# A change to a kernel

A Trainium2 kernel in raw Bass. Each change is traced through the code before it is run; then its result is given, and at the end why.

## The inputs

From the reference program:

~~~python
D_MODEL = 1024
BATCH = 1
SEQ = 512
DEPTH = 1
HGRN_KDIM = 128
HGRN_VDIM = 128
HGRN_HEADS = D_MODEL // HGRN_KDIM
HGRN_WIDTH = HGRN_HEADS * HGRN_KDIM
GLA_CHUNK = 64
SG_CHUNK = 128
SG_GROUP_CH = 128
SG_GROUPS = D_MODEL // SG_GROUP_CH
SG_WIDTH = SG_GROUPS * SG_GROUP_CH
IN_SPLITS = (HGRN_WIDTH, HGRN_WIDTH, HGRN_WIDTH, HGRN_WIDTH, HGRN_WIDTH,
             SG_WIDTH, SG_WIDTH, SG_WIDTH, D_MODEL, D_MODEL)
IN_WIDTH = 5 * HGRN_WIDTH + 3 * SG_WIDTH + 2 * D_MODEL
RMS_EPS = 1e-6
LN_EPS = 1e-5
LB_FLOOR = 1e-20
DEPTH_2 = 2
GRID_W = 64
CTX_LEN = 256
N_MIXERS = 2
BLK = 128
WINDOW = 128
ROPE_BASE = 10000.0
EPS = 1e-6
NEG_INF = -1e30
A_HEADS = 16
A_KV_HEADS = 4
A_GROUP = A_HEADS // A_KV_HEADS
A_HEAD_DIM = 64
A_WIDTH = A_HEADS * A_HEAD_DIM
A_KV_WIDTH = A_KV_HEADS * A_HEAD_DIM
A_IN = A_WIDTH + 2 * A_KV_WIDTH + A_WIDTH
B_HEADS = 16
B_NOPE = 64
B_ROPE = 32
B_V = 64
B_Q_RANK = 256
B_KV_RANK = 128
B_WIDTH = B_HEADS * B_V
_drawn_inputs = setup_inputs
def setup_inputs(seed=0):
    out = dict(first_inputs(seed))
    for name, value in second_inputs(seed + 1).items():
        if name != "x":
            out[name + "_2"] = value
    return out
def setup_inputs(seed=0):
    import zlib
    import numpy as np
    out = dict(_drawn_inputs(seed))
    spreads = {}
    factors = {'gnorm_w': 3.68,
     'ln_w': 5.623,
     'ln_b': 8.0,
     'b_s': 3.073,
     'norm_g_0_2': 8.0,
     'ada_b_0_2': 3.962,
     'a_sinks_0_2': 8.0,
     'norm_g_1_2': 8.0,
     'ada_b_1_2': 5.299,
     'b_q_norm_1_2': 8.0,
     'b_kv_norm_1_2': 8.0}
    for name, (base, spread) in spreads.items():
        noise = np.random.default_rng([zlib.crc32(name.encode()), seed]).standard_normal(out[name].shape)
        drawn = base * np.exp(spread * noise) if base else spread * noise
        out[name] = __import__('jax').numpy.asarray(drawn.astype(out[name].dtype))
    for name, factor in factors.items():
        out[name] = (out[name] * factor).astype(out[name].dtype)
    return out
~~~

## The kernel

This version passes the check below. Parts that the changes do not touch are left out, as marked.

~~~python
import concourse.bass as bass
from concourse import mybir
from contextlib import ExitStack
F32 = mybir.dt.float32
F32R = mybir.dt.float32r
U8 = mybir.dt.uint8
ACT = mybir.ActivationFunctionType
ALU = mybir.AluOpType
AX = mybir.AxisListType
P = 128
D = 1024
KT = D // P
S = 512
# ... lines 14 to 18 left out
STRIP = 256
# ... lines 20 to 30 left out
B_QK = B_NOPE + B_ROPE
ALL = C + S
NC = C // P
# ... lines 34 to 37 left out
    def __init__(self, before, iters, strips, counted=True):
# ... lines 39 to 46 left out
        self.last = before.strips[-2:] if before else ()
# ... lines 48 to 52 left out
        return self.per * it + (self.t0 + 2 * sum(i < s for i in self.split) * (self.per > 0))
    def w(self, s):
        return sum(i < s for i in self.split) % 2
    def j(self, s):
        return sum(i < s and i not in self.split for i in range(len(self.strips)))
    def a(self, it, s):
        m = len(self.strips) - len(self.split)
        return m * it + (self.a0 + sum(i < s and i not in self.split for i in range(len(self.strips))))
def block_kernel(nc, t):
    ctx = ExitStack()
    with ctx:
        place = {"at": (nc.sbuf_base + 63) // 64 * 64}
        def at(name, shape, dtype, offset):
            return nc.alloc_sbuf_tensor_at(name, shape, dtype, offset=offset)
        def region(nbytes):
            start = place["at"]
            place["at"] += (nbytes + 31) // 32 * 32
            assert place["at"] <= nc.sbuf_usable_end, place["at"] - nc.sbuf_usable_end
            return start
        KB = 1024
        r_raw, r_w = region(16 * KB), region(32 * KB)
        r_h, r_ya, r_yb = region(32 * KB), region(32 * KB), region(32 * KB)
        raw = at("raw", [P, 2, 2048], F32, r_raw)
        w_hi = at("w_hi", [P, 2, 2048], F32R, r_w)
        w_lo = at("w_lo", [P, 2, 2048], F32R, r_w + 16 * KB)
        h_hi = at("h_hi", [P, KT, S], F32R, r_h)
        h_lo = at("h_lo", [P, KT, S], F32R, r_h + 16 * KB)
        ya_hi = at("ya_hi", [P, KT, S], F32R, r_ya)
# ... lines 81 to 88 stand in the diff
        a_128 = at("a_128", [P, 2, NT, P], F32, r_ya + 20 * KB)
        a_256 = at("a_256", [P, 2, NT, 2 * P], F32, r_ya + 24 * KB)
        q_new = at("q_new", [P, 2, S], F32, r_yb)
        kf_new = at("kf_new", [P, 2, S], F32, r_yb + 4 * KB)
        v_bn = at("v_bn", [P, NT, 6 * PAIRS], F32, r_yb + 8 * KB)
        ws_sum = at("ws_sum", [P, GCH, P], F32, r_yb + 12 * KB)
# ... lines 95 to 100 stand in the diff
        r_y = region(16 * KB)
        r_tmp = region(8 * KB)
        r_s = region(20 * KB)
        r_mv = region(32 * 4)
        vs = at("vs", [P, NT, D], F32, r_vs)
        x_tok = at("x_tok", [P, NT, D], F32, r_vs)
        xT = at("xT", [P, KT, S], F32, r_y)
        y_a = at("y_a", [P, KT, S], F32, r_y)
        tmp = at("tmp", [P, 4, S], F32, r_tmp)
        v_tok = at("v_tok", [P, NT, 2 * P], F32, r_s)
        tot_b = at("tot_b", [P, 2, C], F32, r_s + 8 * KB)
        u_g = at("u_g", [P, S], F32, r_s + 10 * KB)
        bs_all = at("bs_all", [P, GCH, P], F32, r_s + 12 * KB)
        wsT = at("wsT", [P, GCH, P], F32, r_s + 16 * KB)
        r_masks = region(7 * P)
        ident = at("ident", [P, P], F32, region(512))
        merged = at("merged", [P, KT, S], F32, r_vs)
        hc_hi = at("hc_hi", [P, KT, C], F32R, r_yb)
        hc_lo = at("hc_lo", [P, KT, C], F32R, r_yb + 8 * KB)
        yc_hi = at("yc_hi", [P, KT, C], F32R, r_yb + 16 * KB)
        yc_lo = at("yc_lo", [P, KT, C], F32R, r_yb + 24 * KB)
        q_all = at("q_all", [P, KT, ALL], F32, r_ya)
        va = at("va", [P, NC + NT, A_KV * A_HD], F32, r_ya + 24 * KB)
        k_all = at("k_all", [P, A_KV, ALL], F32, r_yb + 16 * KB)
        g_lat = at("g_lat", [P, KT, S], F32, r_vs)
        g_ctx = at("g_ctx", [P, KT, C], F32, r_s)
        c_tok = at("c_tok", [P, NC, D], F32, r_vs)
        xcT = at("xcT", [P, KT, C], F32, r_s + 8 * KB)
# ... lines 129 to 132 left out
        kh_sk = [at(f"kh_sk{n}", [P, ALL], F32R, r_yb + 6 * KB * n) for n in range(2)]
        kl_sk = [at(f"kl_sk{n}", [P, ALL], F32R, r_yb + 6 * KB * n + 3 * KB) for n in range(2)]
# ... lines 135 to 145 left out
        o_gated = [at(f"o_gated{n}", [P, 2, P], F32, r_ya + 30 * KB + KB * n) for n in range(2)]
        sink_neg = at("sink_neg", [P, A_HEADS], F32, r_w + 31 * KB + 512)
        a_hi6 = at("a_hi6", [P, 6, ALL], F32R, r_yb + 12 * KB)
        a_hi2 = at("a_hi2", [P, 2, ALL], F32R, r_h)
        a_lo = at("a_lo", [P, KT, ALL], F32R, r_ya)
        def a_hi(k):
            return a_hi6[:, k, :] if k < 6 else a_hi2[:, k - 6, :]
        cq_hi = at("cq_hi", [P, 2, S], F32R, r_ya)
        cq_lo = at("cq_lo", [P, 2, S], F32R, r_ya + 4 * KB)
        ckv_hi = at("ckv_hi", [P, ALL], F32R, r_ya + 8 * KB)
        ckv_lo = at("ckv_lo", [P, ALL], F32R, r_ya + 11 * KB)
        cq = at("cq", [P, 2, S], F32, r_ya + 14 * KB)
        ckv = at("ckv", [P, ALL], F32, r_ya + 18 * KB)
        kr = at("kr", [P, ALL], F32, r_ya + 21 * KB)
        cos_b = at("cos_b", [P, S], F32, r_ya + 24 * KB)
        sin_b = at("sin_b", [P, S], F32, r_ya + 26 * KB)
        vb = at("vb", [P, NC + NT, D], F32, r_yb)
        q_b = [at(f"q_b{n}", [P, S], F32, r_h + 16 * KB + 2 * KB * n) for n in range(4)]
        k_b = [at(f"k_b{n}", [P, ALL], F32, b) for n, b in enumerate(
            [r_h + 24 * KB, r_h + 27 * KB, r_ya + 28 * KB, r_ya + 14 * KB])]
        turn_b = [at(f"turn_b{n}", [P, ALL], F32, r_ya + 14 * KB + 3 * KB * n) for n in range(2)]
        prob_b = [at(f"prob_b{n}", [P, ALL], F32, b) for n, b in enumerate(
            [r_s + 3 * KB * i for i in range(6)] + [r_ya + 17 * KB, r_ya + 20 * KB])]
        pT_b = [at(f"pT_b{n}", [P, S], F32, r_yb + 24 * KB + 2 * KB * n) for n in range(4)]
        no_mask = at("no_mask", [P, 1], F32, r_s + 18 * KB)
        r_bc_b = [at(f"r_bc_b{n}", [P, 2, 2, B_V], F32, b) for n, b in enumerate([r_ya + 23 * KB, r_ya + 31 * KB])]
# ... lines 172 to 174 left out
        UP = D
        B_QUADS = B_HEADS // 2 * 2
        B_KEYS = NC + NT
        x_sq1 = at("x_sq1", [P, S], F32, r_yb + 16 * KB)
        x_sq2 = at("x_sq2", [P, S], F32, r_yb + 18 * KB)
        c_junk = at("c_junk", [P, D], F32, r_yb + 20 * KB)
# ... lines 181 to 191 left out
        out_tok = at("out_tok", [P, NT, D], F32, r_yb)
# ... lines 193 to 199 left out
        masks_f = at("masks_f", [P, 7, P], F32, r_ya)
# ... lines 201 to 227 left out
        ada_sb = [at(f"ada_sb{n}", [P, STRIP], F32, b) for n, b in enumerate((r_s + 10 * KB, r_yb + 4 * KB, r_s + 16 * KB))]
        def ada_mid(ph, it, s):
            return ada_sb[0 if ph is heads else 1 if ph is gates and it == 0 else 2]
# ... lines 231 to 238 left out
        def sem(name):
            return ctx.enter_context(nc.semaphore(name))
# ... lines 241 to 246 left out
        s_adasum = sem("s_adasum")
        s_adaev = sem("s_adaev")
        s_czero = sem("s_czero")
        s_free = sem("s_free")
        s_sig = sem("s_sig")
        s_pre = sem("s_pre")
        s_const = sem("s_const")
        s_ones = sem("s_ones")
        s_vt = sem("s_vt")
        s_setup = sem("s_setup")
        s_lbx = sem("s_lbx")
        s_x = [sem(f"s_xin{n}") for n in range(NT)]
        s_mskf = sem("s_mskf")
        s_warm = sem("s_warm")
        s_hi0 = sem("s_hi0")
        s_lo0 = sem("s_lo0")
        s_xt = sem("s_xt")
        s_xe = sem("s_xe")
        s_sq = sem("s_sq")
        s_ms = sem("s_ms")
        s_rs = sem("s_rs")
        s_xsd = sem("s_xsd")
        s_xsa = sem("s_xsa")
        s_vec = sem("s_vec")
        s_hh = sem("s_hh")
        s_hl = sem("s_hl")
        s_gla = sem("s_gla")
        s_gprep = sem("s_gprep")
# ... lines 275 to 280 stand in the diff
        s_grs = sem("s_grs")
        s_y = sem("s_y")
        s_vs = sem("s_vs")
        s_ws = sem("s_ws")
        s_wst = sem("s_wst")
        s_ln = sem("s_ln")
        s_lnp = sem("s_lnp")
        s_wsum = sem("s_wsum")
        s_mix = sem("s_mix")
        s_yb = sem("s_yb")
        s_ybh = sem("s_ybh")
        s_ybl = sem("s_ybl")
        s_yah = sem("s_yah")
        s_yal = sem("s_yal")
        s_mh = sem("s_mh")
        s_ml = sem("s_ml")
        s_x2 = sem("s_x2")
        s_sigg = sem("s_sigg")
        s_preg = sem("s_preg")
        s_sigm = sem("s_sigm")
        s_m = sem("s_m")
        s_in2 = sem("s_in2")
        s_taba = sem("s_taba")
        s_mska = sem("s_mska")
        s_tabb = sem("s_tabb")
        s_ct = sem("s_ct")
        s_ctx = sem("s_ctx")
        s_csq = sem("s_csq")
# ... lines 309 to 381 left out
        s_fstat = sem("s_fstat")
        s_finv = sem("s_finv")
        s_froot = sem("s_froot")
        s_ft = sem("s_ft")
        s_fcp = sem("s_fcp")
        s_fe = [sem("s_fe0"), sem("s_fe1")]
        s_dve = sem("s_dve")
        s_out = sem("s_out")
        block = ctx.enter_context(nc.Block())
        w_in = t["w_in"][0, :, :].rearrange("(k p) n -> p k n", p=P)
        IN = {n: i * D for i, n in enumerate(
            ("q", "ff", "fb", "i", "ga", "u", "v", "gb", "ma", "mb"))}
        ada0 = t["ada_w_0_2"].rearrange("(k p) n -> p k n", p=P)
        ada1 = t["ada_w_1_2"].rearrange("(k p) n -> p k n", p=P)
        wpa = t["w_proj_a"][0, :, :].rearrange("(k p) n -> p k n", p=P)
        wpb = t["w_proj_b"][0, :, :].rearrange("(k p) n -> p k n", p=P)
        w_out = t["w_out"][0, :, :].rearrange("(k p) n -> p k n", p=P)
        heads = Phase(None, PAIRS, HEAD_STRIPS)
        gates = Phase(heads, GCH // 2, GATE_STRIPS)
        merge = Phase(gates, KT // 2, MERGE_STRIPS)
        outs = Phase(merge, KT // 4, OUT_STRIPS)
        a_q = Phase(outs, 2, ("q", "q"))
        a_kv = Phase(a_q, 1, ("k", "v"))
        a_g = Phase(a_kv, 2, ("g", "g"))
        a_out = Phase(a_g, 2, ("o", "o"))
        b_in = Phase(a_out, 1, ("cq", "kv"))
        b_g = Phase(b_in, 2, ("g", "g"))
        b_v = Phase(b_g, 1, ("v", "v"), counted=False)
# ... lines 410 to 415 stand in the diff
        BLOCKS = [[(g, b) for b in quad_blocks(i)] for g, i in QUADS]
        FIRST = [sum(len(b) for b in BLOCKS[:x]) for x in range(A_QUADS + 1)]
        def key_parts(k, i):
            n, lo = P * len(quad_blocks(i)), max(i - 1, NC) * P
            if i < NC or lo == C:
                parts = [(c, k[:, c:min(c + S, n)]) for c in range(0, n, S)]
            else:
                both = bass.AP(tensor=k[:, :].tensor, offset=k[:, :].offset, ap=[k[:, :].ap[0], [lo, 2], [1, C]])
                parts = [(0, both)] + ([(S, k[:, lo + C:lo + n - C])] if n > S else [])
            return parts
        def k_of(a, slot, n=STRIP):
            return a[:, slot, 0:KT * n].rearrange("p (k n) -> p k n", k=KT)
        @block.sync
        def _(sp):
            sp.dma_start(ident[:, :], t["ident"]).then_inc(s_const, 16)
            for n in range(NT):
                sp.dma_start(x_tok[:, n, :], t["x"][0, n * P:(n + 1) * P, :]).then_inc(s_x[n], 16)
            sp.dma_start(k_of(raw, 0), w_in[:, :, IN[HEAD_STRIPS[0]]:IN[HEAD_STRIPS[0]] + STRIP]).then_inc(s_raw[0], 32)
            def load(ph, it, s, src):
                n = ph.n(it, s)
                if s >= 2 or ph.last or not (isinstance(it, int) and it == 0):
                    kinds = (tuple(ph.strips[s - 2:s]) if s >= 2 else
                             tuple(ph.strips[-2:] if not (isinstance(it, int) and it == 0) else ph.last)[s:] + tuple(ph.strips[:s]))
                    splits = sum(k != "ada" for k in kinds)
                    if kinds[0] == "ada":
                        sp.wait_ge(s_ada, ph.a(it, s) - (2 - splits) + 1)
                    else:
                        sp.wait_ge(s_lo, ph.k(it, s) - splits + 1)
                for dst, part in src:
                    sp.dma_start(dst, part).then_inc(s_raw[s % 2], 16 * (2 // len(src)))
            def heads_it(it, s0=0):
                for s, kind in list(enumerate(HEAD_STRIPS))[s0:]:
# ... lines 448 to 450 left out
                    src = (ada0 if kind == "ada" else w_in)[:, :, bass.ds(c, STRIP)]
                    load(heads, it, s, [(k_of(raw, s % 2), src)])
# ... lines 453 to 469 left out
            def merge_it(it):
                c, ca = it * STRIP, 2 * it * STRIP
                for s, kind in enumerate(MERGE_STRIPS):
                    if kind == "ada":
                        src = ada1[:, :, bass.ds(ca + (4 + merge.j(s)) * STRIP, STRIP)]
                    elif kind in ("ma", "mb"):
                        src = w_in[:, :, bass.ds(c + IN[kind], STRIP)]
                    else:
                        src = (wpa if kind == "pa" else wpb)[:, :, bass.ds(c, STRIP)]
                    load(merge, it, s, [(k_of(raw, s % 2), src)])
# ... lines 480 to 510 left out
            for g in range(1, A_KV):
                for half in range(2):
                    low, up_ = slice(half * A_HD, (half + 1) * A_HD), slice((1 - half) * A_HD, (2 - half) * A_HD)
                    sp.wait_ge(s_aql, 2 * (g - 1) + half + 1)
                    dst = q_sk[g % 2][:, :, :].rearrange("p (m h) s -> p m h s", h=2)[up_, :, half, :]
                    sp.dma_start(dst.bitcast(F32), q_all[low, 2 * g:2 * g + 2, :]).then_inc(s_aqd, 16)
# ... lines 517 to 529 left out
            for m in range(B_HEADS // 2):
                if m >= 2:
                    sp.wait_ge(s_lo, b_up.k0 + m - 1)
                src = uq[:, :, 2 * m * B_QK:(2 * m + 2) * B_QK].rearrange("p k (h c) -> p k h c", h=2)
                dst = raw[:, m % 2, UP:UP + 4 * P].rearrange("p (k h c) -> p k h c", k=2, h=2)
                for h in range(2):
                    sp.dma_start(dst[:, :, h, 0:B_QK], src[:, :, h, :]).then_inc(s_rup[m % 2], 16)
                    sp.dma_start(dst[:, :, h, B_QK:P], src[:, :, h, B_NOPE:B_QK]).then_inc(s_rup[m % 2], 16)
# ... lines 538 to 545 left out
        def _(act):
            def hi(ph, it, s, used=None, c=slice(0, 2 * D)):
# ... lines 548 to 551 left out
                elif not (isinstance(done, int) and done <= 0):
                    act.wait_ge(s_proj, done)
                nc.scalar.activation(w_hi[:, ph.w(s), c], raw[:, s % 2, c], ACT.Copy).then_inc(s_hi, 1)
# ... lines 555 to 563 left out
            def hi_half(n):
                c = slice(n * D, (n + 1) * D)
                nc.scalar.activation(w_hi[:, 0, c], raw[:, 0, c], ACT.Copy).then_inc((s_hi0, s_hi)[n], 1)
# ... lines 567 to 574 left out
            for n in range(2, NT):
                nc.scalar.activation(x_tok[:, n, :], x_tok[:, n, :], ACT.Copy, scale=x0_st[:, 2, n:n + 1]).then_inc(s_xsa, 1)
# ... lines 577 to 580 left out
            for k in range(KT):
                act.wait_ge(s_xt, k + 1)
                nc.scalar.activation(h_hi[:, k, :], ps[:, k, :], ACT.Copy, scale=cols("norm_w")[:, k:k + 1]).then_inc(s_hh, 1)
            def set_up():
                act.wait_ge(s_wst, 1)
                nc.scalar.activation(wsT[:, :, :].rearrange("p g s -> p (g s)"), ps[:, 4:6, :].rearrange("p a s -> p (a s)"), ACT.Copy).then_inc(s_wst, 1)
# ... lines 587 to 589 left out
            def ada_part(ph, it, s, bank):
                act.wait_ge(s_ada, ph.a(it, s) + 1)
                nc.scalar.activation(ada_mid(ph, it, s)[:, :], ps[:, bank, 0:STRIP], ACT.Copy).then_inc(s_adasb, 1)
            def ada_out(ph, it, s, bank):
                act.wait_ge(s_adasum, ph.a(it, s) + 1)
                nc.scalar.activation(ada[:, bass.ds(4 * ph.a(it, s), 4)], ps[:, bank, STRIP:STRIP + 4],
                                     ACT.Copy).then_inc(s_adaev, 1)
            def head_tiles(it, first):
                sig = 13 * it
                for s, kind in enumerate(HEAD_STRIPS):
                    if kind == "ada":
                        if first and s == 3:
                            act.wait_ge(s_wsum, 1)
                            nc.scalar.activation(ws_sum[:, :, :].rearrange("p g s -> p (g s)"), ps[:, 4:6, :].rearrange("p a s -> p (a s)"),
                                                 ACT.Copy).then_inc(s_wsum, 1)
                        ada_part(heads, it, s, 6 + heads.j(s))
                        continue
                    x = heads.split.index(s)
                    if x + 1 < NSPLIT_H:
                        hi(heads, it, heads.split[x + 1])
                    else:
                        hi(heads, it + 1, 0)
                    for j in range(2):
                        tt = 2 * x + j
                        if not first:
                            gla_act(it - 1, tt)
                        act.wait_ge(s_proj, heads.t(it, s) + j + 1)
                        bank, a, b = ps[:, j, :], tmp[:, 2 * j, :], tmp[:, 2 * j + 1, :]
                        if kind != "i" and not (first and s == 0):
                            act.wait_ge(s_free, heads.t(it, s) + j - 1)
                        if kind == "v":
                            nc.scalar.activation(a, bank, ACT.Square).then_inc(s_sig, 1)
                            act.wait_ge(s_pre, 2 * it + j + 1)
                            nc.scalar.activation(a, b, ACT.Sigmoid).then_inc(s_sig, 1)
                        elif kind in ("ff", "fb"):
                            nc.scalar.activation(a, bank, ACT.Sigmoid)
                            nc.scalar.activation(b, bank, ACT.Sigmoid, scale=-1.0).then_inc(s_sig, 1)
                        elif kind in ("q", "ga"):
                            nc.scalar.activation(a, bank, ACT.Sigmoid).then_inc(s_sig, 1)
                        if j == 0 and s in (4, 7):
# ... lines 630 to 641 stand in the diff
                if tt == 7:
                    act.wait_ge(s_gla, 13 * g + 9)
                    nc.scalar.activation(a_128[:, :, :, :].rearrange("p h n s -> p (h n s)"),
                                         ps[:, 2:4, :].rearrange("p a s -> p (a s)"), ACT.Copy).then_inc(s_gcp_act, 1)
                if tt == 8:
                    act.wait_ge(s_gla, 13 * g + 10)
                    nc.scalar.activation(a_256[:, :, :, :].rearrange("p h n s -> p (h n s)"),
                                         ps[:, 2:6, :].rearrange("p a s -> p (a s)"), ACT.Copy).then_inc(s_gcp_act, 1)
                if tt == 9:
                    act.wait_ge(s_gla, 13 * g + 11)
                    nc.scalar.activation(qf[:, :, :], ps[:, 2:4, :], ACT.Square).then_inc(s_osq, 1)
                if tt == 10:
                    act.wait_ge(s_gms, g + 1)
                    nc.scalar.activation(g_ms[:, 0, :], g_ms[:, 1, :], ACT.Sqrt).then_inc(s_grs, 1)
                    act.wait_ge(s_grs, 2 * g + 1)
                    nc.scalar.activation(qb[:, :, :].rearrange("p h (n c) -> p (h n) c", c=P),
                                         g_ms[:, 0, :].unsqueeze(2).to_broadcast([P, 2 * NT, P]), ACT.Copy).then_inc(s_grs, 1)
            head_tiles(0, True)
            with act.Fori(1, PAIRS) as it:
                head_tiles(it, False)
            def split_y(g):
                act.wait_ge(s_yb, g + 1)
                nc.scalar.activation(yb_hi[:, g, :], tmp[:, 3, :], ACT.Copy).then_inc(s_ybh, 1)
            g_last = PAIRS - 1
            for g in range(GCH):
                it, s = g // 2, 2 * (g % 2)
                for j in range(2):
                    tt = 2 * g + j
# ... lines 670 to 679 left out
                    if tt >= 12:
                        act.wait_ge(s_y, PAIRS + 1)
                        for k in (2 * (tt - 12), 2 * (tt - 12) + 1):
                            nc.scalar.activation(ya_hi[:, k, :], y_a[:, k, :], ACT.Copy).then_inc(s_yah, 1)
# ... lines 684 to 697 left out
            def merge_act(it):
                for s, kind in enumerate(MERGE_STRIPS):
# ... lines 700 to 714 left out
                    elif s == 5:
# ... lines 716 to 720 left out
            for k in range(KT):
                act.wait_ge(s_m, k // 2 + 1)
                nc.scalar.activation(h_hi[:, k, :], merged[:, k, :], ACT.Copy).then_inc(s_mh, 1)
            act.wait_ge(s_yal, KT)
            for k in range(KT):
                act.wait_ge(s_xt, KT + k + 1)
                nc.scalar.activation(xT[:, k, :], ps[:, 2 + k % 4, :], ACT.Copy).then_inc(s_xe, 1)
# ... lines 728 to 730 left out
            for k in range(KT):
                act.wait_ge(s_ct, k + 1)
                nc.scalar.activation(xcT[:, k, :], ps[:, 6 + k % 2, 0:C], ACT.Copy).then_inc(s_ctx, 1)
# ... lines 734 to 739 left out
            def mod_hi(i, k, n, high, layer, o):
                shift = ada[:, 48 * layer + 2 * k + o:48 * layer + 2 * k + o + 1]
                src, scale = tmp[:, 2 + i % 2, 0:n], mods[:, o, k:k + 1]
                act.wait_ge(s_mt, i + 1)
                if k % 3:
                    if i >= 2:
                        act.wait_ge(s_mlo, i - 1)
                    nc.scalar.activation(ps[:, 6 + i % 2, 0:n], src, ACT.Identity, scale=scale, bias=shift)
                nc.scalar.activation(high, src, ACT.Identity, scale=scale, bias=shift).then_inc(s_mhi, 1)
# ... lines 749 to 787 left out
            for n, (ph, it, s) in enumerate(seq):
                if ph is a_out:
# ... lines 790 to 792 left out
                if ph is a_kv and s == 0:
                    for j in range(2):
                        act.wait_ge(s_kk, j + 1)
                        for hh in range(2):
                            for d in range(2):
                                last = nc.scalar.activation(k_all[d * A_HD:(d + 1) * A_HD, 2 * j + hh, :],
                                                            pair(j)[hh * A_HD:(hh + 1) * A_HD, 0:ALL], ACT.Copy)
                        last.then_inc(s_kd, 1)
                if ph is a_g:
                    for j in range(2):
                        gate_sig(ph, it, s, j, True)
            def a_stage(g, piece):
                if piece == 0:
                    if g >= 2:
                        act.wait_ge(s_asc, 4 * (NC + NT) * (g - 1))
                    nc.scalar.activation(kh_sk[g % 2][:, :], k_all[:, g, :], ACT.Copy).then_inc(s_akh, 1)
                else:
# ... lines 810 to 812 left out
                    nc.scalar.activation(heads_of[r, :, half, :], q_all[r, 2 * g:2 * g + 2, :], ACT.Copy).then_inc(s_aqh, 1)
# ... lines 814 to 819 left out
            def a_even(c):
# ... lines 821 to 823 left out
                nc.scalar.activation(pT[c % 4][:, :], ps[:, 4, :], ACT.Copy).then_inc(s_aph, 1)
            def a_split(g):
                act.wait_ge(s_akl, A_KV)
                act.wait_ge(s_aout, (NC + NT) * (g + 1))
                for k in (2 * g, 2 * g + 1):
                    nc.scalar.activation(a_hi(k), q_all[:, k, :], ACT.Copy).then_inc(s_agh, 1)
# ... lines 830 to 884 left out
            for j in range(2):
                act.wait_ge(s_mt, 4 * KT + j + 1)
                nc.scalar.activation(cq_hi[:, j, :], ps[:, 6 + j, :], ACT.Copy).then_inc(s_mhi, 1)
# ... lines 888 to 891 left out
            for n, (ph, it, s) in enumerate(seq):
                if n + 1 == len(seq):
                    hi(b_v, 0, 0, None, slice(0, UP))
                elif n:
# ... lines 896 to 898 left out
                if n == 0:
                    act.wait_ge(s_mt, 4 * KT + 3)
                    nc.scalar.activation(ckv_hi[:, :], ps[:, 6:8, :].rearrange("p a s -> p (a s)")[:, 0:ALL], ACT.Copy).then_inc(s_mhi, 1)
            hi(b_v, 0, 1, (s_proj, b_v.t0), slice(0, UP))
            def up_hi(m):
# ... lines 904 to 907 left out
                nc.scalar.activation(w_hi[:, m % 2, c], raw[:, m % 2, c], ACT.Copy).then_inc(s_hi, 1)
# ... lines 909 to 913 left out
            def b_copy(c):
# ... lines 915 to 917 left out
                nc.scalar.activation(pT_b[c % 4][:, :], ps[:, 4 + c % 2, :], ACT.Copy).then_inc(s_bcp, 1)
            def b_split(j):
                act.wait_ge(s_bout, 2 * j + 2)
                nc.scalar.activation(b_hi[:, j, :], g_lat[:, j, :], ACT.Copy).then_inc(s_boh, 1)
            up_hi(0)
            for nv in range(1, 2 * B_KEYS, 2):
                act.wait_ge(s_vp, nv + 1)
                nc.scalar.activation(vb[:, nv % B_KEYS, nv // B_KEYS * S:(nv // B_KEYS + 1) * S], ps[:, 1, :],
                                     ACT.Copy).then_inc(s_vba, 1)
# ... lines 927 to 943 left out
            for k in range(KT):
                if k in (2, 4):
                    hi(b_out, 1, k // 2 - 1)
                if k == NT + 1:
                    act.wait_ge(s_ft, 1)
                    for n in range(NT):
                        nc.scalar.activation(out_tok[:, n, 0:S], ps[:, 2 + n, :], ACT.Copy).then_inc(s_fcp, 1)
# ... lines 951 to 958 left out
            for n in range(NT):
                half = out_tok[:, n, 0:S]
                nc.scalar.activation(half, half, ACT.Copy, scale=f_inv[:, 2, n:n + 1]).then_inc(s_fe[0], 1)
        @block.gpsimd
        def _(pool):
# ... lines 964 to 984 left out
            for g in range(GCH):
# ... lines 986 to 989 left out
                elif g:
# ... lines 991 to 1049 left out
            for x in range(A_QUADS):
# ... lines 1051 to 1054 left out
                if g + 1 < A_KV:
                    if i == 0:
                        k_low(g + 1)
                    elif i <= 2:
                        q_low(g + 1, i - 1)
                elif 1 <= i <= 3:
# ... lines 1061 to 1098 left out
        def _(dve):
# ... lines 1100 to 1108 left out
            v.reciprocal(x0_st[:, 1, :], x0_st[:, 1, :]).then_inc(s_ms, 1)
            dve.wait_ge(s_rs, 1)
            for n in range(2):
                v.tensor_scalar(x_tok[:, n, :], x_tok[:, n, :], x0_st[:, 2, n:n + 1], None, ALU.mult).then_inc(s_xsd, 1)
            dve.wait_ge(s_vt, 1)
            v.tensor_copy(vec[:, 0:VROWS], ps[:, 7, 0:VROWS])
            v.tensor_copy(ln_cols[:, :], ps[:, 7, P:P + 2 * GCH]).then_inc(s_vec, 1)
            dve.wait_ge(s_vec, 1)
            for k in range(KT):
                dve.wait_ge(s_hh, k + 1)
                v.scalar_tensor_tensor(h_lo[:, k, :], ps[:, k, :], cols("norm_w")[:, k:k + 1], h_hi[:, k, :].bitcast(F32),
                                       ALU.mult, ALU.subtract).then_inc(s_hl, 1)
            def set_up():
                dve.wait_ge(s_mskf, 16)
                link(v.tensor_copy(masks[:, :, :], masks_f[:, :, :]))
                lbs = cols("lower_bounds").rearrange("p (a k) -> p a k", a=2)
                v.tensor_tensor(lb_raw[:, :, :], lbs, lbs, ALU.subtract).then_inc(s_lbx, 1)
                dve.wait_ge(s_lbx, 2)
                link(v.reciprocal(lb_sum[:, :, :], lb_exp[:, :, :]))
                link(v.tensor_tensor(lb_soft[:, :, :], lb_exp[:, :, :], lb_sum[:, :, :], ALU.mult))
                link(v.tensor_tensor(lb[:, :, :], lb_soft[:, :, :], lb_soft[:, :, :], ALU.subtract))
                link(v.tensor_scalar(lb_floor[:, :, :], lb[:, :, :], LB_FLOOR, None, ALU.max))
                link(v.tensor_scalar(lb_rest[:, :, :], lb[:, :, :], -1.0, 1.0, ALU.mult, ALU.add))
                dve.wait_ge(s_setup, 1)
                dve.wait_ge(s_czero, 1)
                v.tensor_tensor(cT[:, 0:2 * KT].rearrange("p (k o) -> p o k", o=2), c_raw, c_sig[:, :, :],
                                ALU.mult).then_inc(s_setup, 1)
                pairs = ident[:, :].rearrange("p (q r) -> p r q", r=32)[:, 0:2, :]
# ... lines 1137 to 1144 stand in the diff
            def gla_double(g, l):
                b = 2 ** (l - 1)
# ... lines 1147 to 1153 stand in the diff
                tf, tb = [x.rearrange("p (n a) -> p n a", a=2) for x in tots]
                dst = tot_a if l % 2 else tot_b
                if l == 1:
                    dve.wait_ge(s_gcp_act, 3 * g + 1)
                dve.wait_ge(s_gla, 13 * g + l + 1)
# ... lines 1159 to 1167 stand in the diff
                        if d:
                            o.then_inc(s_gprep, 1)
                else:
                    last.then_inc(s_gprep, 1)
            def gla_keep(g, l):
                bank = 2 + 2 * (l % 2)
                v.copy_predicated(a_diag[:, :, :, :].rearrange("p h n s -> p (h n) s"),
                                  masks[:, l - 1, :].unsqueeze(1).to_broadcast([P, 2 * NT, P]),
                                  ps[:, bank:bank + 2, :].rearrange("p a (n s) -> p (a n) s", s=P)).then_inc(s_gcp_dve, 1)
            def gla_norm(g):
                dve.wait_ge(s_gla, 13 * g + 12)
                v.tensor_scalar(g_ms[:, 0, :], ps[:, 4, 0:2 * NT], 1.0 / P, RMS_EPS, ALU.mult, ALU.add).then_inc(s_gcp_dve, 1)
                dve.wait_ge(s_gcp_dve, 9 * g + 8)
                v.reciprocal(g_ms[:, 1, :], g_ms[:, 0, :]).then_inc(s_gms, 1)
            def gla_out(g):
                dve.wait_ge(s_gla, 13 * g + 13)
                gate = y_a[:, bass.ds(2 * g, 2), :]
                v.scalar_tensor_tensor(kb[:, :, :], ps[:, 4:6, :], cols("gnorm_w"), gate, ALU.mult, ALU.mult).then_inc(s_gcp_dve, 1)
                dve.wait_ge(s_gcp_dve, 9 * g + 9)
                v.tensor_tensor(gate, ps[:, 2:4, :], kb[:, :, :], ALU.mult).then_inc(s_y, 1)
                dve.wait_ge(s_y, g + 2)
            def head_tiles(it, first):
                g = it - 1
                sig = 12 * it
                for x, s in enumerate(heads.split):
                    kind = HEAD_STRIPS[s]
                    for j in range(2):
                        tt = 2 * x + j
# ... lines 1196 to 1215 left out
                        elif kind == "ga":
                            sig += 1
                            dve.wait_ge(s_sig, sig)
                            v.tensor_tensor(y_a[:, bass.ds(2 * it + j, 1), :], bank, a, ALU.mult).then_inc(s_free, 1)
                        elif kind == "v":
# ... lines 1221 to 1227 left out
                            v.tensor_tensor(vs[:, 2 * j:2 * j + 2, bass.ds(it * STRIP, STRIP)],
# ... lines 1229 to 1231 left out
                            for n in range(2 * j, 2 * j + 2):
                                v.bn_stats(v_bn[:, n, bass.ds(6 * it, 6)], vs[:, n, bass.ds(it * STRIP, STRIP)])
                        elif kind == "i":
# ... lines 1235 to 1237 left out
                        else:
                            sig += 1
                            d, f, k = (0, f_f, kf_new) if kind == "ff" else (1, f_b, kb_new)
                            dve.wait_ge(s_sig, sig)
                            col = bass.ds(2 * it + j, 1)
# ... lines 1243 to 1246 left out
                    if kind == "fb":
                        dve.wait_ge(s_free, heads.t(it, s) + 2)
                        v.tensor_tensor(k_sum[:, :, :], kf_new[:, :, :], kb_new[:, :, :], ALU.add).then_inc(s_ks, 1)
                assert isinstance(sig, int) is False or sig == 12 * it + 12, sig
# ... lines 1251 to 1321 left out
            def merge_dve(it):
                for x, s in enumerate(merge.split):
                    for j in range(2):
                        col = bass.ds(2 * it + j, 1)
# ... lines 1326 to 1329 left out
                        elif x == 1:
# ... lines 1331 to 1437 left out
            for it in range(a_q.iters):
                for s in range(2):
                    for j in range(2):
# ... lines 1441 to 1443 left out
                        src = ps[:, 4, j * C:(j + 1) * C] if m in (2, 3) else ps[:, 2 * j + 1, 0:C]
                        v.tensor_copy(q_all[:, m, 0:C], src).then_inc(s_free, 1)
# ... lines 1446 to 1455 left out
            for j in range(2):
                dve.wait_ge(s_proj, a_kv.t(0, 1) + j + 1)
                dst = va[:, NC:NC + NT, :] if j == 0 else va[:, 0:NC, :]
                src = ps[:, 2 * j:2 * j + (2, 1)[j], :].rearrange("p a s -> p (a s)").rearrange("p (n c) -> p n c", c=STRIP)
                v.tensor_copy(dst, src).then_inc(s_free, 1)
# ... lines 1461 to 1468 left out
            def a_max(x, h):
# ... lines 1470 to 1475 left out
                src = ps[:, 2 * (u % 2):2 * (u % 2) + 2, :].rearrange("p a s -> p (a s)")[:, 0:n]
                out, low, sink = prob[u % 8][:, 0:n], m_neg[:, u:u + 1], sink_neg[:, A_GROUP * g + h:A_GROUP * g + h + 1]
                if i == NC:
                    mk = bass.AP(tensor=mask_a[:, :].tensor, offset=mask_a[:, :].offset,
                                 ap=[mask_a[:, :].ap[0], [C + BLK, 2], [1, C]])
                    v.tensor_tensor_reduce(out=out.rearrange("p (a b) -> p a b", a=2), in0=src.rearrange("p (a b) -> p a b", a=2),
                                           in1=mk, scale=-float(A_HD) ** -0.5, scalar=sink, op0=ALU.add, op1=ALU.min,
                                           accum_out=low).then_inc(s_amax, 1)
                else:
                    v.tensor_tensor_reduce(out=out, in0=src, in1=mask_a[:, 0:n], scale=-float(A_HD) ** -0.5, scalar=sink,
# ... lines 1486 to 1610 left out
            def up(h, part):
# ... lines 1612 to 1614 left out
                elif part == 1:
# ... lines 1616 to 1626 left out
            def b_max(x, u):
# ... lines 1628 to 1631 left out
                src = ps[:, 2 * (n % 2):2 * (n % 2) + 2, :].rearrange("p a s -> p (a s)")[:, 0:ALL]
                v.tensor_tensor_reduce(out=prob_b[n % 8][:, :], in0=src, in1=no_mask[:, 0:1].to_broadcast([P, ALL]),
# ... lines 1634 to 1676 left out
        def _(pe):
# ... lines 1678 to 1713 left out
            def project(ph, it, s, j, tok, xh=h_hi, xl=h_lo, ready=None):
# ... lines 1715 to 1719 left out
                if tok:
                    for n in range(2):
                        tk = slice((2 * j + n) * P, (2 * j + n + 1) * P)
                        out = ps[:, j, n * STRIP:(n + 1) * STRIP]
                        for k in range(KT):
                            mm(out, h_hi[:, k, tk], wh[:, k, :], start=(k == 0), stop=False)
                            mm(out, h_hi[:, k, tk], wl[:, k, :], start=False, stop=False)
                            last = mm(out, h_lo[:, k, tk], wh[:, k, :], start=False, stop=(k == KT - 1))
# ... lines 1728 to 1732 left out
                        mm(ps[:, j, :], wh[:, k, c], xh[:, k, :], start=(k == 0), stop=False)
                        mm(ps[:, j, :], wh[:, k, c], xl[:, k, :], start=False, stop=False)
                        last = mm(ps[:, j, :], wl[:, k, c], xh[:, k, :], start=False, stop=(k == KT - 1))
                last.then_inc(s_proj, 1)
            def ada_strip(ph, it, s, bank):
                a = ph.a(it, s)
                pe.wait_ge(s_raw[s % 2], 16 * ph.n(it, s) + 32 - 16 * (s % 2))
                if not (isinstance(a, int) and a < 1):
                    pe.wait_ge(s_adaev, a)
                w = k_of(raw, s % 2)
                for k in range(KT):
                    q = k % 4 * 32
                    last = mm(ps[q:q + 32, bank, 0:STRIP], cT[:, 2 * k:2 * k + 32], w[:, k, :], start=(k < 4), stop=(k >= 4))
                last.then_inc(s_ada, 1)
            def ada_sum(ph, it, s, bank):
                pe.wait_ge(s_adasb, ph.a(it, s) + 1)
                for m in range(2):
                    last = mm(ps[:, bank, STRIP + 2 * m:STRIP + 2 * m + 2], ada_mid(ph, it, s)[:, m * P:(m + 1) * P], pick2[:, :],
                              start=True, stop=True)
                last.then_inc(s_adasum, 1)
            def gla(g, step):
                if step == 0:
                    pe.wait_ge(s_ks, g + 1)
                    pe.wait_ge(s_y, g + 1)
                    for h in range(2):
                        for n in range(NT):
                            tk = slice(n * P, (n + 1) * P)
                            last = mm(ps[:, 2 + h, tk], k_sum[:, h, tk], q_new[:, h, tk], start=True, stop=True)
# ... lines 1761 to 1779 stand in the diff
                    for h in range(2):
                        for n in range(NT):
                            q, k = (qb, kb) if n % 2 else (qf, kf)
                            m = n ^ 1
                            last = mm(ps[:, 2 + h, n * P:(n + 1) * P], k[:, h, n * P:(n + 1) * P],
                                      q[:, h, m * P:(m + 1) * P], start=True, stop=True)
                elif step == 9:
                    pe.wait_ge(s_gprep, 9 * g + 9)
                    pe.wait_ge(s_gcp_dve, 9 * g + 7)
                    pe.wait_ge(s_gcp_act, 3 * g + 2)
                    for h in range(2):
                        for n in range(NT):
                            q, k, c = (qf, kf, S // 2) if n < 2 else (qb, kb, 0)
                            last = mm(ps[:, 2 + 2 * h + n // 2, (n % 2) * 2 * P:(n % 2 + 1) * 2 * P],
                                      k[:, h, n * P:(n + 1) * P], q[:, h, c:c + S // 2], start=True, stop=True)
                elif step == 10:
                    pe.wait_ge(s_gcp_act, 3 * g + 3)
                    for h in range(2):
                        for n in range(NT):
                            out = ps[:, 2 + h, n * P:(n + 1) * P]
                            far = [2, 3] if n < 2 else [0, 1]
                            att = [(n, a_diag[:, h, n, :]), (n ^ 1, a_128[:, h, n ^ 1, :])]
                            att += [(m, a_256[:, h, m, (n % 2) * P:(n % 2 + 1) * P]) for m in far]
                            for i, (m, a) in enumerate(att):
                                last = mm(out, v_tok[:, m, h * P:(h + 1) * P], a, start=(i == 0), stop=(i == 3))
                elif step == 11:
                    pe.wait_ge(s_osq, g + 1)
                    for h in range(2):
                        for n in range(NT):
                            last = mm(ps[:, 4, NT * h + n:NT * h + n + 1], qf[:, h, n * P:(n + 1) * P], ones[:, 0:1], start=True, stop=True)
                else:
                    pe.wait_ge(s_grs, 2 * g + 2)
                    for h in range(2):
                        for n in range(NT):
                            last = nc.tensor.transpose(ps[:, 4 + h, n * P:(n + 1) * P], qb[:, h, n * P:(n + 1) * P], ident[:, :])
# ... lines 1815 to 1972 left out
            for j in range(2):
# ... lines 1974 to 1976 left out
                for n in range((NT, NC)[j]):
                    xh, xl = (H, HC)[j]
                    out = ps[:, 2 * j + n // 2, n % 2 * STRIP:(n % 2 + 1) * STRIP]
                    tk = slice(n * P, (n + 1) * P)
                    for k in range(KT):
                        mm(out, xh[:, k, tk], wh[:, k, :], start=(k == 0), stop=False)
                        mm(out, xh[:, k, tk], wl[:, k, :], start=False, stop=False)
                        last = mm(out, xl[:, k, tk], wh[:, k, :], start=False, stop=(k == KT - 1))
# ... lines 1985 to 2113 left out
            def up(h, part):
# ... lines 2115 to 2125 left out
                else:
                    c = slice(UP + (4 + j) * P, UP + (5 + j) * P)
                    tk = slice(C, ALL) if part == 1 else slice(0, C)
                    o = ps[:, 7, 0:S if part == 1 else C]
                    mm(o, w_hi[:, s, c], ckv_hi[:, tk], start=True, stop=False)
                    mm(o, w_hi[:, s, c], ckv_lo[:, tk], start=False, stop=False)
                    last = mm(o, w_lo[:, s, c], ckv_hi[:, tk], start=False, stop=True)
                last.then_inc(s_up, 1)
            for nv in range(2 * B_KEYS):
# ... lines 2135 to 2142 left out
                tk = slice(i * P, (i + 1) * P)
                mm(out, ckv_hi[:, tk], v_cols(w_hi, s), start=True, stop=False)
                mm(out, ckv_hi[:, tk], v_cols(w_lo, s), start=False, stop=False)
                mm(out, ckv_lo[:, tk], v_cols(w_hi, s), start=False, stop=True).then_inc(s_vp, 1)
# ... lines 2147 to 2270 left out
~~~

## The check

Each version is built for the chip and then run in the instruction-level simulator with its race detector on. The run must end, and the outputs must be finite and agree with the reference within bounds. A version can fail by a data race, a semaphore race, a deadlock, NaN or inf, wrong values, a read of memory that it has not written, or a refusal by the build. The simulator fills memory that was never written with NaN and refuses most reads of bytes that still belong to an earlier tile.

## Change 1, to the kernel above

~~~diff
--- before.py
+++ after.py
@@ -81,8 +81,9 @@
         ya_lo = at("ya_lo", [P, KT, S], F32R, r_ya + 16 * KB)
         yb_hi = at("yb_hi", [P, KT, S], F32R, r_yb)
         yb_lo = at("yb_lo", [P, KT, S], F32R, r_yb + 16 * KB)
-        qf = at("qf", [P, 2, S], F32, r_ya)
-        qb = at("qb", [P, 2, S], F32, r_ya + 4 * KB)
+        q_two = at("q_two", [P, 4, S], F32, r_ya)
+        qb = at("qb", [P, 2, S], F32, r_ya)
+        qf = at("qf", [P, 2, S], F32, r_ya + 4 * KB)
         kf = at("kf", [P, 2, S], F32, r_ya + 8 * KB)
         kb = at("kb", [P, 2, S], F32, r_ya + 12 * KB)
         a_diag = at("a_diag", [P, 2, NT, P], F32, r_ya + 16 * KB)
@@ -95,6 +96,7 @@
         kb_new = at("kb_new", [P, 2, S], F32, r_yb + 16 * KB)
         f_f = at("f_f", [P, 2, S], F32, r_yb + 20 * KB)
         f_b = at("f_b", [P, 2, S], F32, r_yb + 24 * KB)
+        k_two = at("k_two", [P, 2, S], F32, r_yb + 24 * KB)
         k_sum = at("k_sum", [P, 2, S], F32, r_yb + 28 * KB)
         tot_a = at("tot_a", [P, 2, S], F32, r_yb + 28 * KB)
         r_vs = region(16 * KB)
@@ -275,6 +277,7 @@
         s_gcp_act = sem("s_gcp_act")
         s_gcp_dve = sem("s_gcp_dve")
         s_kcopy = sem("s_kcopy")
+        s_kdbl = sem("s_kdbl")
         s_ks = sem("s_ks")
         s_osq = sem("s_osq")
         s_gms = sem("s_gms")
@@ -410,6 +413,8 @@
         b_up = Phase(b_v, B_HEADS // 4, ("up", "up"), counted=False)
         b_out = Phase(b_up, 2, ("o", "o"))
         b_out.n0 -= B_HEADS // 2
+        def flat(x):
+            return x[:, :, :].rearrange("p h s -> p (h s)")
         def quad_blocks(i):
             return list(range(NC)) + (list(range(max(i - 1, NC), min(i + 2, NC + NT))) if i >= NC else [])
         QUADS = [(g, i) for g in range(A_KV) for i in range(NC + NT)]
@@ -630,12 +635,24 @@
                             ada_out(heads, it, s - 1, 6 + heads.j(s - 1))
                     if first and s == 0:
                         set_up()
+            def side_of(dst, src, b, side):
+                d, x = [flat(a).rearrange("p (n a b) -> p n a b", a=2, b=b)[:, :, side, :] for a in (dst, src)]
+                return nc.scalar.activation(d, x, ACT.Copy)
             def gla_act(g, tt):
+                if 1 <= tt <= 6:
+                    if tt == 1:
+                        act.wait_ge(s_gprep, 9 * g + 2)
+                    else:
+                        act.wait_ge(s_kdbl, 5 * g + tt - 1)
+                    side_of(k_two, kf, 2 ** tt, 0)
+                    side_of(k_two, kb, 2 ** tt, 1).then_inc(s_kcopy, 1)
                 if tt == 0:
                     act.wait_ge(s_ks, g + 1)
                     act.wait_ge(s_y, g + 1)
+                    nc.scalar.activation(kb[:, :, :], kb_new[:, :, :], ACT.Copy).then_inc(s_kcopy, 1)
                     nc.scalar.activation(kf[:, :, :], kf_new[:, :, :], ACT.Copy)
-                    nc.scalar.activation(kb[:, :, :], kb_new[:, :, :], ACT.Copy).then_inc(s_kcopy, 1)
+                    act.wait_ge(s_kcopy, 8 * g + 1)
+                    side_of(kb_new, kf_new, 1, 0).then_inc(s_kcopy, 1)
                     act.wait_ge(s_gla, 13 * g + 1)
                     nc.scalar.activation(a_diag[:, :, :, :].rearrange("p h n s -> p (h n s)"),
                                          ps[:, 2:4, :].rearrange("p a s -> p (a s)"), ACT.Copy).then_inc(s_gcp_act, 1)
@@ -1137,8 +1154,6 @@
                 v.tensor_reduce(pick2[:, :], pairs, AX.X, ALU.add).then_inc(s_setup, 1)
                 base["n"] = chain["n"]
             base = {}
-            def flat(x):
-                return x[:, :, :].rearrange("p h s -> p (h s)")
             def gla_init(g):
                 v.tensor_tensor(qf[:, :, :], q_new[:, :, :], f_f[:, :, :], ALU.mult)
                 v.tensor_tensor(qb[:, :, :], q_new[:, :, :], f_b[:, :, :], ALU.mult).then_inc(s_gprep, 1)
@@ -1147,7 +1162,7 @@
                 n = 2 * S // (2 * b)
                 if l == 1:
                     tots = [flat(f_f), flat(f_b)]
-                    dve.wait_ge(s_kcopy, g + 1)
+                    dve.wait_ge(s_kcopy, 8 * g + 2)
                 else:
                     src = tot_a if l % 2 == 0 else tot_b
                     tots = [src[:, d, 0:2 * n] for d in range(2)]
@@ -1159,9 +1174,11 @@
                 if l > 1:
                     dve.wait_ge(s_gcp_dve, 9 * g + l - 1)
                 dve.wait_ge(s_gprep, 9 * g + l)
-                for x, side, tot in ((qf, 1, tf[:, :, 0]), (kf, 0, tf[:, :, 1]), (qb, 0, tb[:, :, 1]), (kb, 1, tb[:, :, 0])):
+                for x, side, tot in ((kf, 0, tf[:, :, 1]), (kb, 1, tb[:, :, 0]), (qf, 1, tf[:, :, 0]), (qb, 0, tb[:, :, 1])):
                     xv = flat(x).rearrange("p (n a b) -> p n a b", a=2, b=b)[:, :, side, :]
                     last = v.tensor_tensor(xv, xv, tot.unsqueeze(2).to_broadcast([P, n, b]), ALU.mult)
+                    if x is kb and 2 <= l <= 6:
+                        last.then_inc(s_kdbl, 1)
                 if l < 8:
                     for d, x in enumerate((tf, tb)):
                         o = v.tensor_tensor(dst[:, d, 0:n], x[:, :, 0], x[:, :, 1], ALU.mult)
@@ -1761,19 +1778,19 @@
                 elif step <= 7:
                     b = 2 ** (step - 1)
                     pe.wait_ge(s_gprep, 9 * g + step)
-                    if step == 1:
-                        pe.wait_ge(s_kcopy, g + 1)
-                    elif step == 2:
+                    pe.wait_ge(s_kcopy, 8 * g + step + 1)
+                    if step == 2:
                         pe.wait_ge(s_gcp_act, 3 * g + 1)
-                    else:
+                    elif step > 2:
                         pe.wait_ge(s_gcp_dve, 9 * g + step - 2)
+                    k = kb_new if step == 1 else k_two
                     for h in range(2):
                         for n in range(NT):
                             tk = slice(n * P, (n + 1) * P)
+                            q = q_two[:, h, tk]
+                            q = bass.AP(tensor=q.tensor, offset=q.offset, ap=[q.ap[0], [2 * b, P // (2 * b)], [2 * S + b, 2], [1, b]])
                             o = ps[:, 2 + 2 * (step % 2) + h, tk].rearrange("p (m a b) -> p m a b", a=2, b=b)
-                            for side, q, k in ((1, qf, kf), (0, qb, kb)):
-                                qv = q[:, h, tk].rearrange("p (m a b) -> p m a b", a=2, b=b)[:, :, side, :]
-                                last = mm(o[:, :, side, :], k[:, h, tk], qv, start=True, stop=True)
+                            last = mm(o, k[:, h, tk], q, start=True, stop=True)
                 elif step == 8:
                     pe.wait_ge(s_gprep, 9 * g + 8)
                     pe.wait_ge(s_gcp_dve, 9 * g + 6)
~~~

### Trace

1. Hunks in order.
 - Lines 81–89: `q_two` [P,4,S] at r_ya; `qb` moves to r_ya, `qf` to r_ya+4K.
 - Line 96: `k_two` at r_yb+24K, the bytes of `f_b`.
 - Line 275: semaphore `s_kdbl`.
 - Line 410: `flat` moves to the outer scope; its DVE copy goes.
 - ACT: `side_of`; `gla_act` gains a merge for tt 1..6. At tt 0 the `kb` copy goes first, then the `kf` copy, a wait, and a write into `kb_new`.
 - DVE: the kcopy wait becomes 8g+2; the multiply order becomes kf, kb, qf, qb; `s_kdbl` rises for l 2..6.
 - PE steps 1..7: one matmul instead of two, new kcopy wait, banks 2–5 as before.

2. Does the new moving AP pick the right q? `qb` is 2·512·4 = 4 KiB, so `q_two[:,0:2]` is `qb` and `[:,2:4]` is `qf`. The strides `[2b, P/2b], [2S+b, 2], [1, b]` give, on side 0, qb[h] block 2m. On side 1 they move 1024+b elements on: qf[h] block 2m+1. The removed loop had `(1, qf, kf), (0, qb, kb)`, the same pairing. The largest index, at h=1, n=3, is 896+(128−2b)+1024+b+b−1 = 2047, inside 2048. Partition comes from `q.ap[0]`. The output `(m a b)` is 128 contiguous fp32 columns in one bank. F32 operands are unchanged.

3. Is merging the keys valid? Old side-1 queries met all of `kf`; now they meet `kf` in even blocks and `kb` in odd ones. `gla_keep` copies through `masks[:, l-1]` into `a_diag`. For level l the useful entries pair a query block with its sibling key block: query side 1 with key side 0 (kf), query side 0 with key side 1 (kb). The merged operand has exactly those. The mask construction is not printed, but the doubling code scales only kf side 0 and kb side 1, which fits this reading.

4. kcopy counts. Per g: the kb copy 1, the `kb_new` merge 1, tt 1..6 six more: 8. PE waits `8*g+step+1`: step 1 at 8g+2 (merge into kb_new), step 2 at 8g+3 (tt=1, block 2), step 7 at 8g+8 (tt=6, block 64). Step l uses b = 2^(l−1), and tt = l−1 uses `2 ** tt`, the same block. For g=0, 1 and 3 the bases are 0, 8 and 24, with no skipped count. All increments come from ACT in order.

5. kdbl counts. Double l = 2..6 gives five per g, so after double(l) the value is 5g+l−1. ACT at tt waits 5g+tt−1, which is double(tt). tt=1 uses gprep 9g+2: init gives 9g+1, double(1)'s last product 9g+2. With kf ahead of kb, the increment on `kb` follows both writes on the strict-FIFO VectorE. The qf and qb multiplies after it touch nothing ACT reads here.

6. Could DVE change kf or kb while ACT still reads them? double(2) waits s_gla 13g+3, the end of step 2, which waited for kcopy 8g+3, after both reads of tt=1. Middle trip: double(5) waits 13g+6, step 5, kcopy 8g+6 = tt 4. The last such pair, double(7) and tt 6, follows the same chain. For double(1), `8 * g + 2` comes after the kf copy, earlier on the ACT queue than the merge.

7. Could ACT overwrite `k_two` while PE loads it? tt=2 waits double(2), which waited for step 2 to finish reading. tt=6 waits double(6), hence step 6. First fill: `f_b` is read by `gla_init` and by double(1), including its d=1 product; gprep 9g+2 is raised by that product. The read of f_b is over.

8. `kb_new` is modified in place. Earlier readers: the k_sum add, closed by `s_ks` g+1, and the kb copy, closed by `act.wait_ge(s_kcopy, 8 * g + 1)`. PE step 1 reads it after 8g+2. The kf copy needs no fence against the merge, both only reading `kf_new`.

9. Does the next pair's `f_b` land on a live `k_two`? The fb tile and HEAD_STRIPS lines are left out. There is an indirect bound: `k_sum`, written by DVE at the end of fb, occupies `tot_a`'s bytes, which double(8) reads. So that write must lie after double(8) in DVE order. The f_b half of j=0 comes one tile earlier, near double(7), which waits for step 7, the last reader of `k_two`. If double(7) precedes that tile, this is ordered; the placement is not printed.

10. The tail in the gates phase. `yb_lo[:,4:6]` sits on r_yb+24..28K and `yb_lo[:,0]` on kb_new. ACT at tt=7 waits 13g+9, step 8, past all k_two reads, while yb_lo row 4 belongs to g=4, tiles 8 and 9. Row 0 needs mixer output; ACT at tt=1 already waits for double(1), after step 1. The yb_lo writer's lines are left out. `ada_sb[1]` on kf_new is written by ACT after its tt=1 wait on gprep 9g+2, which double(1) raises behind its kcopy 8g+2 wait, so after ACT's reads of kf_new at tt 0.

11. Can the new ACT waits lock up? ACT at tt now blocks before tile tt's sigmoid until double(tt). The earlier code had this at tt=7: s_gla 13g+9 is step 8, needing gprep 9g+8, double(7). So double(7) precedes DVE's wait for that tile; a uniform placement puts double(l) ahead of tile l for every l. PE step l needs ACT tt = l−1, which comes after tile l−2's sigmoid, already projected. A cycle needs an uneven placement among the missing call lines, which nothing printed suggests.

12. PSUM guards: step 2 keeps gcp_act 3g+1, and `elif step > 2` keeps gcp_dve 9g+step−2, so bank reuse is unchanged. No new engine touches PSUM. All of `k_two` (side 0 and side 1, whole 2·S) is written before step 2. `flat` is defined before both users, and no region grows.

13. Weighing: every printed count matches and the algebra holds. The riskiest access is `k_two` on `f_b`'s bytes, closed at its start by gprep 9g+2 and at its reuse by double(7)'s s_gla wait, given the unprinted tile order. A lock-up through the left-out call placement is the second risk. The forecast is a pass.

Verdict before the run: it passes the check (chance of passing: 77 in 100).

### Result

The version read memory that it had not written, or went out of bounds.

~~~text
RuntimeError: Attempt to read data for sbuf tensor q_two_58 (id: 15) accessed memory that's potentially conflicting with
  - qb_59 (line 66, 
~~~

## Trying a fix

The message says that a read through `q_two` met bytes that still belong to `qb`; it is cut after "line 66, ", so any further names are missing. The change made three allocations over one 8 KiB range: `q_two` at `r_ya`, `qb` on its first 4 KiB and `qf` on its last. `gla_init` and the doubling write only through `qb` and `qf`, while steps 1 to 7 on TensorE read through `q_two[:, h, tk]`, which nothing writes. Trace step 2 checks the addresses but not this ownership. The repair must give writes and reads one allocation. Making `qb` and `qf` slices of `q_two` covers every user at its existing address. `k_two` needs no such change: both sides are written through it before it is read.

~~~diff
--- before.py
+++ after.py
@@ -83,6 +83,6 @@
         yb_lo = at("yb_lo", [P, KT, S], F32R, r_yb + 16 * KB)
         q_two = at("q_two", [P, 4, S], F32, r_ya)
-        qb = at("qb", [P, 2, S], F32, r_ya)
-        qf = at("qf", [P, 2, S], F32, r_ya + 4 * KB)
+        qb = q_two[:, 0:2, :]
+        qf = q_two[:, 2:4, :]
         kf = at("kf", [P, 2, S], F32, r_ya + 8 * KB)
         kb = at("kb", [P, 2, S], F32, r_ya + 12 * KB)
~~~

Every write to `qb` or `qf` now belongs to `q_two`, so the merged read finds its own bytes. Addresses, sizes and counts stay the same. Slicing and `rearrange` on these views resemble what other operands already do, and `x is kb` still compares the same object. The remaining risks are a left-out use that needs a tensor handle, and a second fault in the unprinted tile order around `k_two` and `f_b`. Both weigh less than the direct cure. Chance of passing: 80 in 100.

The patched version passed the check.

The run confirms that one allocation for writer and reader ends the refusal, and that no further fault shows in the simulator; the patched version was not run on a chip. Addresses, operand patterns and waits are unchanged, so the patch only quiets the check on a program that does the same as before. It gives up no part of the change. "The change made three allocations" is not exact: `qb` and `qf` existed and were swapped; only `q_two` was added.

## Why change 1 failed

The deciding rule is in the check: the simulator "refuses most reads of bytes that still belong to an earlier tile". Ownership goes by the allocation that wrote the bytes, even where the addresses are the intended ones. Before the change TensorE, in steps 1 to 7, read `qf` and `qb` under the names that VectorE had written.

A chip would read the intended bytes: the operand is one start address and step/count pairs, as the Trainium skill's SBUF page says. Only the checker objects.

The trace in hindsight. Step 2 went wrong. It placed `q_two[:,0:2]` on `qb` and `[:,2:4]` on `qf` by address, and checked that the largest index is 2047. It assumed that equal bytes under another name can be read. No step asked who writes `q_two`, although the check's own text states the refusal.

Step 12 verified exactly that for `k_two` and left `q_two` out. Step 13 then named `k_two` as the riskiest access. The stride arithmetic of step 2 and the counts 8g and 5g of steps 4 and 5 stand on recount, and the patched version keeps those lines.

To carry over. When a change adds a second raw allocation over bytes that other tensors write, find a write under the new name before its first read. If there is none, this simulator refuses most such reads although the addresses match, whereas slices of one tensor pass.
